# Two transformer layers: block-sparse then differential attention, each with gated MLP

A Trainium2 kernel in Tile, and a series of changes to it. Each change is traced through the code, then its result is given.

Weights are planned as `items` and `units`, fetched by `nc.sync` into tiles of tag `w` (31 slots) in planned order, and handed out by `use` as a high and a low part, so that `mm3` forms each product from three matmuls accumulated in a PSUM bank. `weave` interleaves a generator of attention work with a generator of projection steps: each number the first one yields is the number of projection steps taken there. In the second layer `heads` is a pipeline in which a head passes `scores` and `exps`, then `combine` and `trans`, then `values`, then `finish`, one stage per step, and `finish` writes one of four slices of an `o4` pair. The steps `first` and `second` of `out_proj` multiply those slices with the output weights on `pe`. Data dependencies follow the order in which the code writes and reads a tile, and each tag's slots limit how many of its tiles live at once.

## The inputs

The reference program's inputs, by name, type and shape:

~~~text
x: float32 [1, 256, 1024]
c: float32 [1, 1024]
positions: int32 [1, 256]
ln_mix_g: float32 [2, 1024]
ln_mlp_g: float32 [2, 1024]
w_ada: float32 [2, 1024, 6144]
b_ada: float32 [2, 6144]
w_mlp_in: float32 [2, 1024, 4096]
w_mlp_out: float32 [2, 4096, 1024]
nsa_w_in: float32 [1, 1024, 2608]
nsa_b_gate: float32 [1, 48]
nsa_q_gain: float32 [1, 64]
nsa_k_gain: float32 [1, 3, 64]
nsa_pe_k: float32 [1, 32, 64]
nsa_w_ck1: float32 [1, 2048, 128]
nsa_w_ck2: float32 [1, 128, 64]
nsa_pe_v: float32 [1, 32, 64]
nsa_w_cv1: float32 [1, 2048, 128]
nsa_w_cv2: float32 [1, 128, 64]
nsa_w_out: float32 [1, 1024, 1024]
diff_w_in: float32 [1, 1024, 3072]
diff_q_gain: float32 [1, 64]
diff_k_gain: float32 [1, 64]
diff_lq1: float32 [1, 64]
diff_lk1: float32 [1, 64]
diff_lq2: float32 [1, 64]
diff_lk2: float32 [1, 64]
diff_subln_g: float32 [1, 128]
diff_w_out: float32 [1, 1024, 1024]
~~~

## The kernel

This version passes the check below. Parts that the changes do not touch are left out, as marked.

~~~python
import math
from contextlib import ExitStack
import concourse.bass as bass
import concourse.tile as tile
from concourse import mybir
from concourse._compat import with_exitstack
F32 = mybir.dt.float32
F32R = mybir.dt.float32r
I32 = mybir.dt.int32
AF = mybir.ActivationFunctionType
ALU = mybir.AluOpType
AX = mybir.AxisListType
PSUM = bass.MemoryType.PSUM
P = 128
D = 1024
KT = D // P
S = 256
DFF = 4096
EPS = 1e-6
NEG = -1e30
LAM_INIT = 0.8 - 0.6 * math.exp(-0.3 * 1)
RND = 12582912.0
INV2PI = 0.15915494309189535
PI2 = (6.28125, 0.0019350051879882812, 3.0199157663446334e-07)
HALF_PI = 1.5707963267948966
@with_exitstack
def body(ctx: ExitStack, tc: tile.TileContext, a):
    nc = tc.nc
    vec, act, pool, pe = nc.vector, nc.scalar, nc.gpsimd, nc.tensor
    cp = ctx.enter_context(tc.tile_pool(name="cp", bufs=1))
    wp = ctx.enter_context(tc.tile_pool(name="wp", bufs=1))
    tp = ctx.enter_context(tc.tile_pool(name="tp", bufs=1))
    ap_ = ctx.enter_context(tc.tile_pool(name="ap", bufs=1))
    sp = ctx.enter_context(tc.tile_pool(name="sp", bufs=1))
    pp = ctx.enter_context(tc.tile_pool(name="pp", bufs=1, space=PSUM))
    def bank(tag="tr"):
        return pp.tile([P, 512], F32, name=tag, tag=tag, bufs={"acc": 4, "sc": 2, "tr": 2}[tag])
    def tmp():
        return tp.tile([P, 512], F32, name="t", tag="t", bufs=8)
    def w4(name, dt=F32):
        return wp.tile([P, 1024], dt, name=name, tag="w", bufs=31)
    def q4():
        return w4("q4").rearrange("p (i s) -> p i s", i=4)
    def z4():
        return w4("z4", F32R).rearrange("p (i s) -> p i s", i=4)
    def small(shape, name, bufs=3, dt=F32):
        return sp.tile(shape, dt, name=name, tag=name, bufs=bufs)
    def split(h, l, src):
        act.copy(h, src)
        vec.tensor_tensor(l, src, h.bitcast(F32), op=ALU.subtract)
    def mm3(out, x, w, start, stop):
        pe.matmul(out, x[0], w[0], start=start, stop=False, skip_group_check=True)
        pe.matmul(out, x[0], w[1], start=False, stop=False, skip_group_check=True)
        pe.matmul(out, x[1], w[0], start=False, stop=stop, skip_group_check=True)
    look, ahead_dma = [3], [16]
    items, units = [], []
    pos = {"dma": 0, "unit": 0}
    def k2(r):
        return r.rearrange("p (k n) -> p k n", k=2)
    def k4(r):
        return r.rearrange("p (k n) -> p k n", k=4)
    def whole(r):
        return r
    def plan(*srcs, n=1024):
        items.append(srcs)
        units.append(("w", len(items) - 1, n))
        return len(units) - 1
    def plan_ada(l, c0, fin):
        st = {}
        for k in range(KT):
            items.append([(whole, a["w_ada"][l, k * P : (k + 1) * P, c0 : c0 + 1024])])
            units.append(("a", len(items) - 1, st, k, fin))
    def plan_ada_pe(src, fin):
        for j in range(4):
            items.append(src(j))
        units.append(("p", len(items) - 4, fin))
    def plan_first(j):
        def src(i):
            w = a["w_ada"][0, 256 * i : 256 * i + 256].rearrange("(k p) n -> p k n", p=P)
            return [((lambda r, e=e: k2(r)[:, :, 256 * e : 256 * e + 256]), w[:, :, c0 : c0 + 256])
                    for e, c0 in enumerate((256 * j, D + 256 * j))]
        def fin(acc):
            cs = ada_cols_pe(acc)
            set_shift(0, 0, 2 * j, cs[:, 0:2])
            set_scale(0, 0, 2 * j, cs[:, 2:4])
        plan_ada_pe(src, fin)
    done = {}
    raws = {}
    def issue(n):
        while pos["dma"] < min(len(items), n):
            i = pos["dma"]
            pos["dma"] += 1
            raws[i] = w4("wr")
            for f, src in items[i]:
                nc.sync.dma_start(f(raws[i]), src)
# ... lines 96 to 133 left out
    def done_to(u, hold=None):
        while pos["unit"] <= u:
            do_unit(hold)
    def use(u):
        ahead = 0
        for v in range(u, len(units)):
            if units[v][0] == "w":
                ahead += 1
                if ahead > look[0] - 1:
                    break
            done_to(v)
        h, l = done.pop(u)
        return lambda c, w: (h[:, c : c + w], l[:, c : c + w])
    def weave(side, fill):
        for n in side:
            for _ in range(n or 0):
                next(fill, None)
        for _ in fill:
            pass
    def chain(*gens):
        for g in gens:
            yield from g
    ident = cp.tile([P, P], F32, name="ident")
    consts = cp.tile([P, 384 + 8 + 34 + 8], F32, name="consts")
# ... lines 158 to 162 left out
    NR = 44
# ... lines 164 to 167 left out
    xt = cp.tile([P, 2, D], F32, name="xt")
# ... lines 169 to 182 left out
    nhalf = cp.tile([P, 1], F32, name="nhalf")
    vec.memset(nhalf, -0.5)
    onesP = cp.tile([P, P], F32, name="onesP")
    vec.memset(onesP, 1.0)
    vec.memset(rows, 0.0)
    condz = cp.tile([P, 8, 32], F32, name="condz")
# ... lines 189 to 191 left out
    def rsqrt_mean(ss, w, shape, name):
        m, r, t = (small(shape, name + c) for c in "mrt")
        vec.tensor_scalar(m, ss, 1.0 / w, EPS, op0=ALU.mult, op1=ALU.add)
        act.activation(t, m, AF.Ln)
        act.activation(r, t, AF.Exp, scale=-0.5)
        vec.tensor_tensor(t, r, r, op=ALU.mult)
        vec.tensor_tensor(t, t, m, op=ALU.mult)
        vec.tensor_scalar(t, t, -0.5, 1.5, op0=ALU.mult, op1=ALU.add)
        vec.tensor_tensor(r, r, t, op=ALU.mult)
        return r
# ... lines 202 to 209 left out
    cond = cp.tile([P, 8], F32, name="cond")
# ... lines 211 to 213 left out
    for l in range(2):
        for m in range(2):
            modA[l, m] = cp.tile([P, 8], F32, name=f"mA{l}{m}")
            modB[l, m] = cp.tile([P, 8], F32, name=f"mB{l}{m}")
    gates_row = {}
    def ada_cols_pe(acc):
        bk = bank()
        for b in range(4):
            pe.transpose(bk[:, b * P : (b + 1) * P], acc[:, b * P : (b + 1) * P], ident)
        cs = small([P, 8], "acs", 2)[:, 0:4]
        vec.reduce_sum(cs, bk.rearrange("p (b r s) -> p b r s", b=4, s=32)[:, :, :, 0], axis=AX.X)
        return cs
# ... lines 226 to 239 left out
    def set_shift(l, m, k0, cs):
        n = cs.shape[1]
        b0 = 48 * l + 24 * m + k0
        vec.tensor_tensor(modB[l, m][:, k0 : k0 + n], cs, bcol[:, b0 : b0 + n], op=ALU.add)
    def set_scale(l, m, k0, cs):
        n = cs.shape[1]
        b0 = 48 * l + 24 * m + 8 + k0
        c0 = 96 + 16 * m + 8 * l + k0
        A = modA[l, m][:, k0 : k0 + n]
        vec.tensor_tensor(A, cs, bcol[:, b0 : b0 + n], op=ALU.add)
        vec.scalar_tensor_tensor(A, A, 1.0, bcol[:, c0 : c0 + n], op0=ALU.add, op1=ALU.mult)
    def fin_shift(l, m):
        return lambda acc: set_shift(l, m, 0, ada_cols(acc))
    def fin_scale(l, m):
        return lambda acc: set_scale(l, m, 0, ada_cols(acc))
    def gate_bias(l, m):
        g = cp.tile([P, D], F32, name="g", tag="g", bufs=1)
        c0 = (2 + 3 * m) * D
        nc.gpsimd.dma_start(g, a["b_ada"][l : l + 1, c0 : c0 + D].to_broadcast([P, D]))
        return g
    def gate_half(g, n, acc):
        bk = bank()
        pe.matmul(bk, onesP, acc, start=True, stop=True)
        ns = slice(n * 512, (n + 1) * 512)
        vec.tensor_tensor(g[:, ns], bk, g[:, ns], op=ALU.add)
    def fin_gate(l, m):
        def f(acc):
            g = gate_bias(l, m)
            for n in range(2):
                gate_half(g, n, acc[:, n * 512 : (n + 1) * 512])
            gates_row[l, m] = g
        return f
    def plan_part_pe(l, m, j):
        g = {}
        def src(n):
            c0 = (3 * m + j) * D + 512 * n
            return lambda i: [(k2, a["w_ada"][l, 256 * i : 256 * i + 256, c0 : c0 + 512]
                               .rearrange("(k p) n -> p k n", p=P))]
        def fin(n):
            def f(acc):
                if j < 2:
                    (set_shift, set_scale)[j](l, m, 4 * n, ada_cols_pe(acc))
                    return
                if n == 0:
                    g[0] = gate_bias(l, m)
                gate_half(g[0], n, acc)
                gates_row[l, m] = g[0]
            return f
        return [lambda n=n: plan_ada_pe(src(n), fin(n)) for n in range(2)]
    def plan_part(l, m, j):
        fin = (fin_shift(l, m), fin_scale(l, m), fin_gate(l, m))[j]
        plan_ada(l, (3 * m + j) * D, fin)
    w_in = a["nsa_w_in"].rearrange("o (k p) n -> p (o k) n", p=P)
    w_dif = a["diff_w_in"].rearrange("o (k p) n -> p (o k) n", p=P)
    w_no = a["nsa_w_out"].rearrange("o (f h i d) n -> (o f) h d i n", f=2, h=2, i=4)
    w_do = a["diff_w_out"].rearrange("o (f i p) n -> p (o f) i n", f=2, i=4)
    def plan_rows(src3, c0, parts=((), (), (), ())):
        us = []
        for i in range(4):
            us.append(plan((k2, src3[:, 2 * i : 2 * i + 2, c0 : c0 + 512])))
            for q in parts[i]:
                q()
        return us
    def plan_nsa_out(f, n):
        return [plan(*[((lambda r, h=h: k2(r[64 * h : 64 * h + 64])), w_no[f, h, :, 2 * e : 2 * e + 2, n * 512 : (n + 1) * 512])
                       for h in range(2)]) for e in range(2)]
    def plan_diff_out(f, n):
        return [plan((k2, w_do[:, f, 2 * e : 2 * e + 2, n * 512 : (n + 1) * 512])) for e in range(2)]
    U = {}
    for k in range(KT):
        if k == 0:
            plan_first(0)
            U["first", 0] = len(units) - 1
        U["kv", k] = [plan((lambda r, n=n: r[:, 0:n], w_in[:, k, c0 : c0 + n]), n=n)
                      for c0, n in ((1024, 1024), (2048, 560))]
        if k in (1, 3, 5):
            plan_first((k + 1) // 2)
            U["first", (k + 1) // 2] = len(units) - 1
    U["q", 0] = plan_rows(w_in, 0)
    g1, h2, c2 = (plan_part_pe(0, m, j) for m, j in ((0, 2), (1, 0), (1, 1)))
    U["q", 1] = plan_rows(w_in, 512, ((), g1[0:1], (), g1[1:2]))
    U["o", 0] = plan_nsa_out(0, 0)
    h2[0]()
    h2[1]()
    U["o", 0] += plan_nsa_out(0, 1)
    c2[0]()
    c2[1]()
    U["o", 1] = plan_nsa_out(1, 0) + plan_nsa_out(1, 1)
    def plan_mlp(l, extra):
        w1 = a["w_mlp_in"][l].rearrange("(k p) n -> p k n", p=P)
        w2 = a["w_mlp_out"][l].rearrange("(f p) n -> p f n", p=P)
        NB = DFF // 512
        def up(b):
            for f2 in range(2):
                c0 = b * 512 + f2 * 256
                U["up", l, b, f2] = [plan((k4, w1[:, 4 * e : 4 * e + 4, c0 : c0 + 256])) for e in range(2)]
        def down(b):
            for n in range(2):
                U["dn", l, b, n] = [plan((k2, w2[:, 4 * b + 2 * e : 4 * b + 2 * e + 2, n * 512 : (n + 1) * 512]))
                                    for e in range(2)]
        up(0)
        for b in range(1, NB):
            up(b)
            if extra and b > 1:
                plan_part(*extra.pop(0))
            down(b - 1)
        down(NB - 1)
    plan_mlp(0, [(0, 1, 2), (1, 0, 0), (1, 0, 1), (1, 1, 0)])
    g1, c2 = (plan_part_pe(1, m, j) for m, j in ((0, 2), (1, 1)))
    fills = {1: g1, 2: c2}
    for j, nm in enumerate(("k", "q", "v", "k", "q", "v")):
        c0 = {"q": 0, "k": 1024, "v": 2048}[nm] + 512 * (j // 3)
        U["d" + nm, j // 3] = plan_rows(w_dif, c0, ((), fills[j][0:1], (), fills[j][1:2]) if j in fills else [()] * 4)
    for f in range(2):
        U["do", f] = plan_diff_out(f, 0) + plan_diff_out(f, 1)
    plan_mlp(1, [(1, 1, 2)])
    def sum_sq(t, n, ss):
        act.activation(tmp(), xt[:, t, n * 512 : (n + 1) * 512], AF.Square, accum_out=ss[:, 0, n : n + 1])
        if n == 0:
            vec.tensor_scalar(ss[:, 1, 0:1], ss[:, 0, 0:1], 1.0 / D, EPS, op0=ALU.mult, op1=ALU.add)
        else:
            vec.scalar_tensor_tensor(ss[:, 1, 1:2], ss[:, 0, 1:2], 1.0 / D, ss[:, 1, 0:1], op0=ALU.mult, op1=ALU.add)
    pows = []
    def norm_rows(t, ss):
        r = small([P, 1], "lnr")
        pows.append(pool.tensor_tensor(r, ss[:, 1, 1:2], nhalf, op=ALU.pow))
        xh = [tmp(), tmp()]
        vec.tensor_scalar(xh[0], xt[:, t, 0:512], r, None, op0=ALU.mult)
        act.mul(xh[1], xt[:, t, 512:1024], r)
        return xh
    bcol = cp.tile([P, P], F32, name="bcol")
    hh = ap_.tile([P, KT, S], F32R, name="hh", tag="hh")
    hl = ap_.tile([P, KT, S], F32R, name="hl", tag="hl")
# ... lines 373 to 393 left out
    nc.sync.dma_start(consts, a["consts"][:, 128:])
    issue(ahead_dma[0])
    ctx.enter_context(tc.issue_after(pows[-1].ins))
    for r0, n, src in (
# ... lines 398 to 406 left out
    gbg = cp.tile([P, 128], F32, name="gbg")
    for c0, src in ((0, a["nsa_q_gain"][:, 0:16]), (16, a["nsa_k_gain"][0, 1:2, 0:16]), (32, a["nsa_k_gain"][0, 2:3, 0:16]),
                    (48, a["diff_q_gain"][:, 0:16]), (64, a["diff_k_gain"][:, 0:16]), (80, a["nsa_b_gate"])):
        n = src.shape[1]
        nc.gpsimd.dma_start(gbg[:, c0 : c0 + n], src.to_broadcast([P, n]))
    for j, n in enumerate(("diff_lq1", "diff_lq2", "diff_lk1", "diff_lk2")):
        nc.gpsimd.dma_start(rows[40 + j : 41 + j, 0:64], a[n])
    b_kc, b_vc, b_ks = bank("acc"), bank("acc"), bank("acc")
    b_m = [bank("acc"), bank("sc")]
    b_v = [bank("sc"), bank("tr")]
    def modulate(k):
        hk = hf4[k // 4][:, k % 4]
        i = act.activation(hk, hk, AF.Identity, scale=modA[0, 0][:, k : k + 1], bias=modB[0, 0][:, k : k + 1])
        split(hh[:, k], hl[:, k], hk)
        return i
    def kv_products(k):
        wu = [done.pop(u) for u in U["kv", k]]
        def w_(c, n):
            return tuple(z[:, c % 1024 : c % 1024 + n] for z in wu[c // 1024])
# ... lines 426 to 439 left out
    def rotary():
# ... lines 441 to 452 left out
        trig = cp.tile([P, 2, 2, 8], F32, name="trig")
# ... lines 454 to 457 left out
    def tables():
        cols = cp.tile([P, NR], F32, name="cols")
# ... lines 460 to 468 left out
        grot = cp.tile([P, 5], F32, name="grot")
# ... lines 470 to 473 left out
        csg = cp.tile([P, 5, 2, 2, 2, 8], F32, name="csg")
# ... lines 475 to 487 left out
    for k in range(KT):
        g = kv_products(k)
        if k % 2 == 0:
# ... lines 491 to 493 left out
            if k == 4:
                cols, bg, pe2, gq_full, gk0, subg, grot, csg = tables()
            next(g)
            next(g)
            if k < 6:
                done_to(U["first", k // 2 + 1], held)
        elif k < 7:
            next(g)
            held.pop()()
            next(g)
            modulate(k + 1)
            done_to(U["kv", k + 1][-1])
            modulate(k + 2)
        else:
            done_to(U["q", 0][1])
            next(g)
            next(g)
    startup.close()
    ctx.enter_context(tc.issue_after(ld_i.ins))
    def rope(q, j, t, nh):
        q2 = q[:, :, 0:16].rearrange("p h (r f) -> p h r f", r=2)
        A = small([P, 8, 2, 8], "ropeA", 1)[:, 0:nh]
        B = small([P, 8, 2, 8], "ropeB", 1)[:, 0:nh]
        for o, cs in ((A, 0), (B, 1)):
            vec.tensor_tensor(o, q2, csg[:, j, cs, t][:, None, :, :].to_broadcast([P, nh, 2, 8]), op=ALU.mult)
        vec.tensor_tensor(q[:, :, 0:8], A[:, :, 0], B[:, :, 1], op=ALU.subtract)
        vec.tensor_tensor(q[:, :, 8:16], A[:, :, 1], B[:, :, 0], op=ALU.add)
    def head_norms(blocks, j, nh, finish, perm=False, plain=None, fill=1):
        n = nh * 64
        rs, qs = [], []
        for b in blocks:
            sq = tmp()[:, 0:n]
            act.activation(sq, b, AF.Square)
            ss = small([P, 8], "hns")[:, 0:nh]
            vec.reduce_sum(ss, sq.rearrange("p (h d) -> p h d", d=64), axis=AX.X)
            rs.append(rsqrt_mean(ss, 64, [P, nh], f"hn{nh}"))
        yield fill
        for b, r in zip(blocks, rs):
            q = small([P, 512], "qn", 2)[:, 0:n]
            qh, src = (z.rearrange("p (h d) -> p h d", d=64) for z in (q, b))
            if perm:
                for h in range(2):
                    vec.tensor_tensor(qh.rearrange("p (i h) d -> p h i d", h=2)[:, h], src[:, 4 * h : 4 * h + 4],
                                      r[:, 4 * h : 4 * h + 4, None].to_broadcast([P, 4, 64]), op=ALU.mult)
            else:
                vec.tensor_tensor(qh, src, r[:, :, None].to_broadcast([P, nh, 64]), op=ALU.mult)
            qs.append(q)
        yield fill
        if plain is not None:
            for t, q in enumerate(qs):
                bk = bank()
                for i in range(n // P):
                    pe.transpose(bk[:, i * P : (i + 1) * P], q[:, i * P : (i + 1) * P], ident)
                plain(t, bk)
        for t, q in enumerate(qs):
            rope(q.rearrange("p (h d) -> p h d", d=64), j, t, nh)
        yield fill
        for t, q in enumerate(qs):
            bk = bank()
            for i in range(n // P):
                pe.transpose(bk[:, i * P : (i + 1) * P], q[:, i * P : (i + 1) * P], ident)
            finish(t, bk)
    def new_kz():
        k = w4("kz").rearrange("p (g h s) -> p g h s", g=2, h=2)
        for h in range(2):
            pool.memset(k[64 * (1 - h) : 64 * (1 - h) + 64, :, h], 0.0)
        return k
    def to_kz(j, kzs):
        def f(t, bk):
            for i, k in enumerate(kzs):
                for h in range(2):
                    ps_ = slice(64 * h, 64 * h + 64)
                    vec.tensor_scalar(k[ps_, :, h, t * P : (t + 1) * P],
                                      bk[ps_, 2 * i * P : (2 * i + 2) * P].rearrange("p (g s) -> p g s", g=2),
                                      grot[ps_, j : j + 1], None, op0=ALU.mult)
        return f
    def to_q4(dst, gain):
        def f(t, bk):
            act.activation(dst[:, :, t * P : (t + 1) * P], bk.rearrange("p (i s) -> p i s", i=4), AF.Copy, scale=gain)
        return f
    def proj_first(us):
        bks = [bank("acc") for _ in range(2)]
        ws = [use(u) for u in us]
        for t in range(2):
            ts = slice(t * P, (t + 1) * P)
            for k in range(KT):
                mm3(bks[t], (hh[:, k, ts], hl[:, k, ts]), ws[k // 2](k % 2 * 512, 512), k == 0, k == KT - 1)
        return bks
    def proj_rows(us):
        bks = [bank("acc") for _ in range(2)]
        def steps():
            for e, u in enumerate(us):
                w = use(u)
                for k2 in range(2):
                    k = 2 * e + k2
                    for t in range(2):
                        ts = slice(t * P, (t + 1) * P)
                        mm3(bks[t], (hh[:, k, ts], hl[:, k, ts]), w(k2 * 512, 512), k == 0, k == KT - 1)
                yield
        return bks, steps()
    kz = [new_kz() for _ in range(2)]
    vt = [w4("vt") for _ in range(2)]
    vcp = [v[:, 512:1024].rearrange("p (g i d) -> p g i d", g=2, i=4) for v in vt]
    gates = cp.tile([P, 2, 16, 3], F32, name="gates")
    gcmp = cp.tile([P, 2, 16], F32, name="gcmp")
    kcbd = cp.tile([P, 2, 2, 16], F32, name="kcbd")
    pool.memset(kcbd, 0.0)
    kc2 = []
    for bk in (b_kc, b_vc):
        c2 = tmp().rearrange("p (g j) -> p g j", g=4)
        for gp in range(2):
            for h in range(2):
                for par in range(2):
                    src = bk[64 * h : 64 * h + 64, gp * S : gp * S + S].rearrange("p (j r) -> p r j", r=2)[:, par]
                    (act.copy if par else vec.tensor_copy)(c2[64 * par : 64 * par + 64, 2 * gp + h], src)
        kc2.append(c2)
    for br in range(2):
        for t in range(2):
            vps = b_m[t][:, 0:256] if br == 0 else b_v[t][:, 0:256]
            act.copy(vt[t][:, 256 * br : 256 * br + 256], vps)
    def kv_post():
        yield from head_norms([b_ks[:, 0:256], b_ks[:, 256:512]], 1, 4, to_kz(1, kz[0:1]))
        yield from head_norms([b_m[0][:, 256:512], b_m[1][:, 256:512]], 2, 4, to_kz(2, kz[1:2]))
        for t in range(2):
            gz = small([P, 48], "gz", 2)
            vec.tensor_tensor(gz, b_v[t][:, 256:304], bg, op=ALU.add)
            act.activation(gz, gz, AF.Exp, scale=-1.0)
            vec.tensor_scalar(gz, gz, 1.0, None, op0=ALU.add)
            vec.reciprocal(gates[:, t].rearrange("p h j -> p (h j)"), gz)
            vec.tensor_scalar(gcmp[:, t], gates[:, t, :, 0], rowm[:, t : t + 1], None, op0=ALU.mult)
        yield 0
    def compress():
        hb = bank()
        for kv in range(2):
            z = w4("z").rearrange("p (m g c) -> p m g c", m=16, g=4)
            pool.memset(z[:, :, :, 15], 0.0)
            for mh in range(2):
                for g in range(4):
                    vec.tensor_tensor(z[:, 8 * mh : 8 * mh + 8, g, 0:15],
                                      kc2[kv][:, g, 8 * mh : 8 * mh + 120].rearrange("p (c m) -> p m c", m=8),
                                      pe2[kv][:, 8 * mh : 8 * mh + 8][:, :, None].to_broadcast([P, 8, 15]), op=ALU.add)
            zs.append(z)
            yield 0
        for m in range(16):
            for kv in range(2):
# ... lines 639 to 685 left out
    def cmp_branch(hf, qC):
        bk = bank()
        for i in range(4):
            pe.matmul(bk[32 * i : 32 * i + 32, 0:256], kcbd[:, hf].rearrange("p h c -> p (h c)"), qC[:, i], start=True,
                      stop=True, skip_group_check=True, tile_position=(0, 32 * i))
        sT = tmp()[:, 0:256]
        act.copy(sT, bk[:, 0:256])
        bk = bank()
        for t in range(2):
            pe.transpose(bk[:, t * P : (t + 1) * P], sT[:, t * P : (t + 1) * P], ident)
        sc = tmp()[:, 0:256].rearrange("p (t e c) -> p t e c", t=2, e=8)
        bv = bk[:, 0:256].rearrange("p (t e c) -> p t e c", t=2, e=8)
        mx = small([P, 2, 8], "cmx", 2)
        for t in range(2):
            vec.tensor_tensor(sc[:, t], bv[:, t], mcmp[:, t][:, None, :].to_broadcast([P, 8, 16]), op=ALU.add)
        vec.reduce_max(mx, sc, axis=AX.X)
        vec.tensor_tensor(sc, sc, mx[:, :, :, None].to_broadcast([P, 2, 8, 16]), op=ALU.subtract)
        act.activation(sc, sc, AF.Exp, scale=0.125)
        sm = small([P, 2, 8], "csm", 2)
        vec.reduce_sum(sm, sc, axis=AX.X)
        vec.reciprocal(sm, sm)
        gv = gcmp[:, :, 8 * hf : 8 * hf + 8].rearrange("p t (h i) -> p t i h", h=2)
        smv = sm.rearrange("p t (i h) -> p t i h", h=2)
        for t in range(2):
            vec.tensor_tensor(smv[:, t], smv[:, t], gv[:, t], op=ALU.mult)
        vec.tensor_tensor(sc, sc, sm[:, :, :, None].to_broadcast([P, 2, 8, 16]), op=ALU.mult)
        yield 1 - hf
        bk = bank()
        for t in range(2):
            pe.transpose(bk[:, t * P : (t + 1) * P], sc[:, t].rearrange("p e c -> p (e c)"), ident)
        pc = small([P, S], "pcT", 2)
        act.copy(pc, bk[:, 0:256])
        pcs[hf] = pc
    pcs = {}
    T2 = ((0, slice(0, 128)), (1, slice(128, 384)))
    def score_banks(q, k):
        p0, p1 = bank("sc"), bank("sc")
        pe.matmul(p0[:, 0:256], q[:, 0:P], k[:, :, 0:P], start=True, stop=True)
        pe.matmul(p1, q[:, P:S], k, start=True, stop=True)
        return p0, p1
    def mask_max(bks, pr, mx):
        for t, (bk, w, m) in enumerate(zip(bks, (P, S), (cmask[:, P:], cmask))):
            for h in range(2):
                vec.tensor_tensor_reduce(pr[:, h, T2[t][1]], bk[:, h * w : (h + 1) * w], m, 1.0, -3e38, ALU.add, ALU.max,
                                         mx(h, t))
    class Pair:
        def __init__(s, hf, i, qT):
            s.hf, s.i, s.qT = hf, i, qT
            s.mx, s.nb, s.sm = (small([P, 2, 2, 2], n) for n in ("mx", "nb", "sm"))
            s.pr = ap_.tile([P, 2, 2, 384], F32, name="pr", tag="pr", bufs=2)
            s.pts = {}
        def scores(s, br):
            mask_max(score_banks(s.qT[:, s.i], kz[br][:, s.hf]), s.pr[:, br],
                     lambda h, t: s.mx[:, br, h, t : t + 1])
            vec.tensor_scalar(s.nb[:, br], s.mx[:, br], -0.125, None, op0=ALU.mult)
        def exps(s, br):
            for h in range(2):
                for t, sl in T2:
                    act.activation(s.pr[:, br, h, sl], s.pr[:, br, h, sl], AF.Exp, scale=0.125,
                                   bias=s.nb[:, br, h, t : t + 1], accum_out=s.sm[:, br, h, t : t + 1])
        def norms(s, br):
            vec.reciprocal(s.sm[:, br], s.sm[:, br])
            a0 = 8 * s.hf + s.i
            vec.tensor_tensor(s.sm[:, br], s.sm[:, br],
                              gates[:, :, a0 : a0 + 5 : 4, 1 + br].rearrange("p t h -> p h t"), op=ALU.mult)
        def scale(s, br, h):
            for t, sl in T2:
                vec.tensor_scalar(s.pr[:, br, h, sl], s.pr[:, br, h, sl], s.sm[:, br, h, t : t + 1], None, op0=ALU.mult)
        def trans(s, br, h):
            tb = bank()
            for e in range(3):
                pe.transpose(tb[:, e * P : (e + 1) * P], s.pr[:, br, h, e * P : (e + 1) * P], ident)
            pt = small([P, 384], "pT", 4)
            act.copy(pt, tb[:, 0:384])
            s.pts[br, h] = pt
        def values(s, oh, ol):
            ob = bank()
            g0 = 2 * s.hf
            for br in range(2):
                for h in range(2):
                    vs = slice(256 * br + 64 * (g0 + h), 256 * br + 64 * (g0 + h) + 64)
                    pe.matmul(ob[64 * h : 64 * h + 64, 0:256], vt[0][:, vs], s.pts[br, h][:, 0:256], start=br == 0,
                              stop=False, skip_group_check=True)
                for h in range(2):
                    vs = slice(256 * br + 64 * (g0 + h), 256 * br + 64 * (g0 + h) + 64)
                    pe.matmul(ob[64 * h : 64 * h + 64, P:S], vt[1][:, vs], s.pts[br, h][:, 256:384], start=False,
                              stop=False, skip_group_check=True)
            for h in range(2):
                pe.matmul(ob[64 * h : 64 * h + 64, 0:256], vcp[s.hf][:, h, s.i], pcs[s.hf], start=False, stop=True,
                          skip_group_check=True)
            split(oh[:, s.i], ol[:, s.i], ob[:, 0:256])
    def pairs(hf, qT, prev=None):
        for i in range(4):
            cur = Pair(hf, i, qT)
            cur.scores(0)
            yield 0
            if prev is not None:
                for h in range(2):
                    prev.scale(0, h)
                    prev.trans(0, h)
            cur.scores(1)
            cur.exps(0)
            yield 1 if hf == 0 or i > 0 else 0
            if prev is not None:
                for h in range(2):
                    prev.scale(1, h)
                    prev.trans(1, h)
                yield 0
                prev.values(*o4[prev.hf])
            cur.exps(1)
            cur.norms(0)
            cur.norms(1)
            prev = cur
        left.append(prev)
    def drain(prev):
        yield 1
        for br in range(2):
            for h in range(2):
                prev.scale(br, h)
                prev.trans(br, h)
        yield 1
        prev.values(*o4[prev.hf])
    left = []
    def out_proj(o, us0, us1, g, l, m):
        bks = [[bank("acc") for _ in range(2)] for _ in range(2)]
        def one(f, n, e, w, t):
            for i in (2 * e, 2 * e + 1):
                ts = slice(t * P, (t + 1) * P)
                mm3(bks[t][n], (o[f][0][:, i, ts], o[f][1][:, i, ts]), w((i - 2 * e) * 512, 512), f == 0 and i == 0,
                    f == 1 and i == 3)
        def first():
            for n in range(2):
                for e in range(2):
                    w = use(us0[2 * n + e])
                    for t in range(2):
                        one(0, n, e, w, t)
                    yield
        def second():
            ws = [use(u) for u in us1]
            for t in range(2):
                for n in range(2):
                    for e in range(2):
                        one(1, n, e, ws[2 * n + e], t)
                    yield t, n
        return bks, first(), second()
    def residual(t, n, bk, g):
        ns = slice(n * 512, (n + 1) * 512)
        y = tmp()
        vec.tensor_tensor(y, bk, g[:, ns], op=ALU.mult)
        vec.tensor_tensor(xt[:, t, ns], xt[:, t, ns], y, op=ALU.add)
    def prenorm(l, m, t, ss):
        xh = norm_rows(t, ss)
        ts = slice(t * P, (t + 1) * P)
        for q in range(2):
            bk = bank()
# ... lines 841 to 843 left out
            for j in range(4):
                k = 4 * q + j
                act.activation(h4[:, j], bk[:, j * P : (j + 1) * P], AF.Identity, scale=modA[l, m][:, k : k + 1],
                               bias=modB[l, m][:, k : k + 1])
            qs = slice(4 * q, 4 * q + 4)
            vec.tensor_copy(hh[:, qs, ts], h4)
            vec.tensor_tensor(hl[:, qs, ts], h4, hh[:, qs, ts].bitcast(F32), op=ALU.subtract)
    def sublayer_end(steps, bks, g, l, m):
        for t, n in steps:
            if n == 0:
                ss = small([P, 2, 2], "lnss")
            residual(t, n, bks[t][n], gates_row[g])
            sum_sq(t, n, ss)
            if n == 1:
                prenorm(l, m, t, ss)
    def mlp(l):
        NB = DFF // 512
        hid = {}
        acc = [[bank("acc") for _ in range(2)] for _ in range(2)]
        def relu2(bk):
            r = tmp()
            act.activation(r, bk, AF.Relu)
            s2 = tmp()
            act.activation(s2, r, AF.Square)
            return s2
        def up_first(zh, zl):
            ws = [[use(u) for u in U["up", l, 0, f2]] for f2 in range(2)]
            for t in range(2):
                ts = slice(t * P, (t + 1) * P)
# ... lines 873 to 882 left out
        def up(b):
            zh, zl = z4(), z4()
            if b:
                bks = [bank("sc") for _ in range(2)]
            if b == 0:
                up_first(zh, zl)
            else:
                for f2 in range(2):
                    for e, u in enumerate(U["up", l, b, f2]):
                        w = use(u)
                        for k4_ in range(4):
                            k = 4 * e + k4_
                            for f in range(2):
                                mm3(bks[f2][:, f * S : (f + 1) * S], w(k4_ * 256 + f * P, P), (hh[:, k], hl[:, k]),
                                    k == 0 and f == 0, k == KT - 1)
                    fs = slice(2 * f2, 2 * f2 + 2)
                    split(zh[:, fs].rearrange("p f s -> p (f s)"), zl[:, fs].rearrange("p f s -> p (f s)"),
                          relu2(bks[f2]))
            hid[b] = (zh, zl)
        def down_part(b, zs, t, n, e, w):
            ts = slice(t * P, (t + 1) * P)
            for f in (2 * e, 2 * e + 1):
                mm3(acc[t][n], (zs[0][:, f, ts], zs[1][:, f, ts]), w((f - 2 * e) * 512, 512), b == 0 and f == 0,
                    b == NB - 1 and f == 3)
        def down(b):
            zs = hid.pop(b)
            for n in range(2):
                for e, u in enumerate(U["dn", l, b, n]):
                    w = use(u)
                    for t in range(2):
                        down_part(b, zs, t, n, e, w)
        def last():
            zs = hid.pop(NB - 1)
            ws = [[use(u) for u in U["dn", l, NB - 1, n]] for n in range(2)]
            for t in range(2):
                for n in range(2):
                    for e in range(2):
                        down_part(NB - 1, zs, t, n, e, ws[n][e])
                    yield t, n
        look[0], ahead_dma[0] = 6, 14
        up(0)
        for b in range(1, NB):
            up(b)
            down(b - 1)
        return acc, last()
    look[0], ahead_dma[0] = 4, 10
    bq0, g0 = proj_rows(U["q", 0])
    weave(chain(kv_post(), compress()), g0)
    o4 = [(z4(), z4()) for _ in range(2)]
    bq1, g1 = proj_rows(U["q", 1])
    qT0, qC0 = q4(), q4()
    weave(chain(head_norms(bq0, 0, 8, to_q4(qT0, grot[:, 0:1]), True, to_q4(qC0, gq_full)), cmp_branch(0, qC0),
                pairs(0, qT0)), g1)
    qT1, qC1 = q4(), q4()
    bks, first, second = out_proj(o4, U["o", 0], U["o", 1], None, 0, 1)
    weave(chain(head_norms(bq1, 0, 8, to_q4(qT1, grot[:, 0:1]), True, to_q4(qC1, gq_full), 0), cmp_branch(1, qC1),
                pairs(1, qT1, left.pop()), (x for _ in range(1) for x in drain(left.pop()))), first)
    sublayer_end(second, bks, (0, 0), 0, 1)
    acc, last = mlp(0)
    sublayer_end(last, acc, (0, 1), 1, 0)
    look[0], ahead_dma[0] = 5, 10
    o4 = [(z4(), z4()) for _ in range(2)]
    lp = small([64, 2], "lp", 1)
    vec.tensor_tensor(lp, cols[0:64, 40:42], cols[0:64, 42:44], op=ALU.mult)
    lps = bank()
    pe.matmul(lps[:, 0:2], onesP[0:64, :], lp, start=True, stop=True)
    le = small([P, 2], "le", 1)
    act.activation(le, lps[:, 0:2], AF.Exp)
    nlam = cp.tile([P, 1], F32, name="nlam")
    vec.tensor_tensor(nlam, le[:, 0:1], le[:, 1:2], op=ALU.subtract)
    vec.tensor_scalar(nlam, nlam, LAM_INIT, -1.0, op0=ALU.add, op1=ALU.mult)
    class Head:
        def __init__(s, h, qT):
            s.h, s.i, s.qT = h, h % 4, qT
            s.mx, s.nb, s.sm = (small([P, 2, 2], n) for n in ("dmx", "dnb", "dsm"))
            s.pr = ap_.tile([P, 2, 2, 384], F32, name="pr", tag="pr", bufs=2)[:, 0]
        def scores(s):
            mask_max(score_banks(s.qT[:, s.i], kz[s.h // 2][:, s.h % 2]), s.pr, lambda c, t: s.mx[:, t, c : c + 1])
            vec.tensor_scalar(s.nb, s.mx, -0.125, None, op0=ALU.mult)
        def exps(s):
            for c in range(2):
                for t, sl in T2:
                    act.activation(s.pr[:, c, sl], s.pr[:, c, sl], AF.Exp, scale=0.125, bias=s.nb[:, t, c : c + 1],
                                   accum_out=s.sm[:, t, c : c + 1])
        def combine(s):
            vec.reciprocal(s.sm, s.sm)
            vec.tensor_scalar(s.sm[:, :, 1], s.sm[:, :, 1], nlam, None, op0=ALU.mult)
            for t, sl in T2:
                vec.tensor_scalar(s.pr[:, 0, sl], s.pr[:, 0, sl], s.sm[:, t, 0:1], None, op0=ALU.mult)
                vec.scalar_tensor_tensor(s.pr[:, 0, sl], s.pr[:, 1, sl], s.sm[:, t, 1:2], s.pr[:, 0, sl],
                                         op0=ALU.mult, op1=ALU.add)
        def trans(s):
            tb = bank()
            for e in range(3):
                pe.transpose(tb[:, e * P : (e + 1) * P], s.pr[:, 0, e * P : (e + 1) * P], ident)
            s.pt = small([P, 384], "pT", 4)
            act.copy(s.pt, tb[:, 0:384])
        def values(s):
            ob = bank()
            hs = slice(s.h * P, (s.h + 1) * P)
            pe.matmul(ob[:, 0:P], s.pt[:, 0:P], vt[0][:, hs], start=True, stop=True)
            pe.matmul(ob[:, P:S], s.pt[:, P : 2 * P], vt[0][:, hs], start=True, stop=False)
            pe.matmul(ob[:, P:S], s.pt[:, 2 * P : 3 * P], vt[1][:, hs], start=False, stop=True)
            sq = tmp()[:, 0:P]
            ss = small([P, 2], "dss")
            for t in range(2):
                act.activation(sq, ob[:, t * P : (t + 1) * P], AF.Square, accum_out=ss[:, t : t + 1])
            r = rsqrt_mean(ss, 128, [P, 2], "dn")
            s.on = small([P, 512], "qn", 2)[:, 0:256].rearrange("p (t d) -> p t d", t=2)
            for t in range(2):
                vec.tensor_scalar(s.on[:, t], ob[:, t * P : (t + 1) * P], r[:, t : t + 1], None, op0=ALU.mult)
        def finish(s):
            bk = bank()
            for t in range(2):
                pe.transpose(bk[:, t * P : (t + 1) * P], s.on[:, t], ident)
            oh, ol = (z[:, s.i] for z in o4[s.h // 4])
            act.activation(oh, bk[:, 0:256], AF.Copy, scale=subg)
            vec.scalar_tensor_tensor(ol, bk[:, 0:256], subg, oh.bitcast(F32), op0=ALU.mult, op1=ALU.subtract)
    def heads(hs, qT, fill):
        live = []
        for h in list(hs) + [None] * 3:
            live.insert(0, Head(h, qT) if h is not None else None)
            del live[4:]
            c = live + [None] * (4 - len(live))
            if c[0]:
                c[0].scores()
            if c[1]:
                c[1].combine()
                c[1].trans()
            if c[0]:
                c[0].exps()
            yield fill
            if c[3]:
                c[3].finish()
            if c[2]:
                c[2].values()
    def v_evac(j, bks):
        for t in range(2):
            act.copy(vt[t][:, 512 * j : 512 * j + 512], bks[t])
        yield 0
    kz = [new_kz() for _ in range(4)]
    vt = [w4("vt") for _ in range(2)]
    bk0 = proj_first(U["dk", 0])
    bq0, gq = proj_rows(U["dq", 0])
    weave(head_norms(bk0, 4, 8, to_kz(4, kz[0:2])), gq)
    bv0, gv = proj_rows(U["dv", 0])
    qT0 = q4()
    weave(head_norms(bq0, 3, 8, to_q4(qT0, grot[:, 3:4])), gv)
    bk1, gk = proj_rows(U["dk", 1])
    weave(v_evac(0, bv0), gk)
    bq1, gq = proj_rows(U["dq", 1])
    bq1s = bq1
    weave(chain(head_norms(bk1, 4, 8, to_kz(4, kz[2:4])), heads(range(0, 2), qT0, 1)), gq)
    bv1, gv = proj_rows(U["dv", 1])
    qT1 = q4()
    weave(chain(head_norms(bq1, 3, 8, to_q4(qT1, grot[:, 3:4])), heads(range(2, 4), qT0, 1)), gv)
    bks, first, second = out_proj(o4, U["do", 0], U["do", 1], None, 1, 1)
    weave(chain(v_evac(1, bv1), heads(range(4, 8), qT1, 1)), first)
    sublayer_end(second, bks, (1, 0), 1, 1)
    acc, last = mlp(1)
    ov = a["out"].rearrange("o (t p) d -> p (o t) d", p=P)
    for t, n in last:
        residual(t, n, acc[t][n], gates_row[1, 1])
        ns = slice(n * 512, (n + 1) * 512)
        nc.sync.dma_start(ov[:, t, ns], xt[:, t, ns])
def shape_constants():
    import numpy as np
    c = np.zeros((P, 512 + 8 + 34 + 8), np.float32)
    c[:, 0:128] = np.eye(P)
    p = np.arange(P)
    c[:, 256:384] = np.where(p[None, :] <= p[:, None], 0.0, NEG)
    c[:, 384:512] = (p[None, :] // 64) == (p[:, None] // 64)
    c[:, 512:520] = np.float32(500000.0) ** (-np.arange(0, 16, 2, dtype=np.float32) / np.float32(16))
    for t in range(2):
        tok = t * P + p
        for j in range(16):
# ... lines 1059 to 1064 left out
_INS = ['x', 'c', 'positions', 'ln_mix_g', 'ln_mlp_g', 'w_ada', 'b_ada', 'w_mlp_in', 'w_mlp_out', 'nsa_w_in',
# ... lines 1066 to 1068 left out
def kernel(**inputs):
    import numpy as np
    import concourse.bacc as bacc
    from concourse.bass_utils import run_bass_kernel_spmd
    nc = bacc.Bacc("TRN2", target_bir_lowering=False, num_devices=1)
    arrays, args = {}, {}
    def add(name, arr):
        arrays[f"in_{name}_dram"] = arr
        args[name] = nc.dram_tensor(f"in_{name}_dram", arr.shape, mybir.dt.from_np(arr.dtype),
                                    kind="ExternalInput").ap()
# ... lines 1079 to 1081 left out
    args["out"] = nc.dram_tensor("out_0_dram", (1, S, D), F32, kind="ExternalOutput").ap()
# ... lines 1083 to 1087 left out
~~~

## The check

Each version is built for the chip and then run in the instruction-level simulator with its race detector on. The run must end, and the outputs must be finite and agree with the reference within bounds. A version can fail by a data race (a PSUM bank conflict among them), a semaphore race, a deadlock, NaN or inf, wrong values, a read of memory that it has not written, or a refusal by the build. The simulator fills memory that was never written with NaN and refuses most reads of bytes that still belong to an earlier tile. Tile gives a tile its slot at its first write; tiles of one tag take their slots in the order in which the code first writes them, while other ready work may be reordered; a deadlock over slots is found when the kernel is built.

## Change 1, to the kernel above

~~~diff
--- before.py
+++ after.py
@@ -303,8 +303,8 @@
     def plan_nsa_out(f, n):
         return [plan(*[((lambda r, h=h: k2(r[64 * h : 64 * h + 64])), w_no[f, h, :, 2 * e : 2 * e + 2, n * 512 : (n + 1) * 512])
                        for h in range(2)]) for e in range(2)]
-    def plan_diff_out(f, n):
-        return [plan((k2, w_do[:, f, 2 * e : 2 * e + 2, n * 512 : (n + 1) * 512])) for e in range(2)]
+    def plan_diff_out(f, n, e):
+        return plan((k2, w_do[:, f, 2 * e : 2 * e + 2, n * 512 : (n + 1) * 512]))
     U = {}
     for k in range(KT):
         if k == 0:
@@ -350,8 +350,8 @@
     for j, nm in enumerate(("k", "q", "v", "k", "q", "v")):
         c0 = {"q": 0, "k": 1024, "v": 2048}[nm] + 512 * (j // 3)
         U["d" + nm, j // 3] = plan_rows(w_dif, c0, ((), fills[j][0:1], (), fills[j][1:2]) if j in fills else [()] * 4)
-    for f in range(2):
-        U["do", f] = plan_diff_out(f, 0) + plan_diff_out(f, 1)
+    U["do", 0] = [plan_diff_out(0, n, e) for e in range(2) for n in range(2)]
+    U["do", 1] = [plan_diff_out(1, n, e) for n in range(2) for e in range(2)]
     plan_mlp(1, [(1, 1, 2)])
     def sum_sq(t, n, ss):
         act.activation(tmp(), xt[:, t, n * 512 : (n + 1) * 512], AF.Square, accum_out=ss[:, 0, n : n + 1])
@@ -563,9 +563,9 @@
             for i, k in enumerate(kzs):
                 for h in range(2):
                     ps_ = slice(64 * h, 64 * h + 64)
-                    vec.tensor_scalar(k[ps_, :, h, t * P : (t + 1) * P],
-                                      bk[ps_, 2 * i * P : (2 * i + 2) * P].rearrange("p (g s) -> p g s", g=2),
-                                      grot[ps_, j : j + 1], None, op0=ALU.mult)
+                    act.activation(k[ps_, :, h, t * P : (t + 1) * P],
+                                   bk[ps_, 2 * i * P : (2 * i + 2) * P].rearrange("p (g s) -> p g s", g=2), AF.Copy,
+                                   scale=grot[ps_, j : j + 1])
         return f
     def to_q4(dst, gain):
         def f(t, bk):
@@ -806,7 +806,7 @@
         yield 1
         prev.values(*o4[prev.hf])
     left = []
-    def out_proj(o, us0, us1, g, l, m):
+    def out_proj(o, us0, us1, by_n=True):
         bks = [[bank("acc") for _ in range(2)] for _ in range(2)]
         def one(f, n, e, w, t):
             for i in (2 * e, 2 * e + 1):
@@ -934,7 +934,7 @@
     weave(chain(head_norms(bq0, 0, 8, to_q4(qT0, grot[:, 0:1]), True, to_q4(qC0, gq_full)), cmp_branch(0, qC0),
                 pairs(0, qT0)), g1)
     qT1, qC1 = q4(), q4()
-    bks, first, second = out_proj(o4, U["o", 0], U["o", 1], None, 0, 1)
+    bks, first, second = out_proj(o4, U["o", 0], U["o", 1])
     weave(chain(head_norms(bq1, 0, 8, to_q4(qT1, grot[:, 0:1]), True, to_q4(qC1, gq_full), 0), cmp_branch(1, qC1),
                 pairs(1, qT1, left.pop()), (x for _ in range(1) for x in drain(left.pop()))), first)
     sublayer_end(second, bks, (0, 0), 0, 1)
@@ -998,10 +998,10 @@
             oh, ol = (z[:, s.i] for z in o4[s.h // 4])
             act.activation(oh, bk[:, 0:256], AF.Copy, scale=subg)
             vec.scalar_tensor_tensor(ol, bk[:, 0:256], subg, oh.bitcast(F32), op0=ALU.mult, op1=ALU.subtract)
-    def heads(hs, qT, fill):
+    def heads(qTs):
         live = []
-        for h in list(hs) + [None] * 3:
-            live.insert(0, Head(h, qT) if h is not None else None)
+        for h in list(range(8)) + [None] * 3:
+            live.insert(0, Head(h, qTs[h // 4]) if h is not None else None)
             del live[4:]
             c = live + [None] * (4 - len(live))
             if c[0]:
@@ -1011,11 +1011,16 @@
                 c[1].trans()
             if c[0]:
                 c[0].exps()
-            yield fill
+            yield 1
             if c[3]:
                 c[3].finish()
             if c[2]:
                 c[2].values()
+    def take(g, n):
+        for _ in range(n):
+            f = next(g, None)
+            if f is not None:
+                yield f
     def v_evac(j, bks):
         for t in range(2):
             act.copy(vt[t][:, 512 * j : 512 * j + 512], bks[t])
@@ -1028,16 +1033,17 @@
     bv0, gv = proj_rows(U["dv", 0])
     qT0 = q4()
     weave(head_norms(bq0, 3, 8, to_q4(qT0, grot[:, 3:4])), gv)
+    qTs = [qT0]
+    hd = heads(qTs)
     bk1, gk = proj_rows(U["dk", 1])
-    weave(v_evac(0, bv0), gk)
+    weave(chain(v_evac(0, bv0), take(hd, 2)), gk)
     bq1, gq = proj_rows(U["dq", 1])
-    bq1s = bq1
-    weave(chain(head_norms(bk1, 4, 8, to_kz(4, kz[2:4])), heads(range(0, 2), qT0, 1)), gq)
+    weave(chain(head_norms(bk1, 4, 8, to_kz(4, kz[2:4])), take(hd, 2)), gq)
     bv1, gv = proj_rows(U["dv", 1])
-    qT1 = q4()
-    weave(chain(head_norms(bq1, 3, 8, to_q4(qT1, grot[:, 3:4])), heads(range(2, 4), qT0, 1)), gv)
-    bks, first, second = out_proj(o4, U["do", 0], U["do", 1], None, 1, 1)
-    weave(chain(v_evac(1, bv1), heads(range(4, 8), qT1, 1)), first)
+    qTs.append(q4())
+    weave(chain(head_norms(bq1, 3, 8, to_q4(qTs[1], grot[:, 3:4])), take(hd, 2)), gv)
+    bks, first, second = out_proj(o4, U["do", 0], U["do", 1], False)
+    weave(chain(v_evac(1, bv1), take(hd, 9)), first)
     sublayer_end(second, bks, (1, 0), 1, 1)
     acc, last = mlp(1)
     ov = a["out"].rearrange("o (t p) d -> p (o t) d", p=P)
~~~

The change plans `U["do", 0]` with `e` outermost, gives `out_proj` an unused `by_n` argument, moves `to_kz` to `act`, and runs all second-layer heads from one generator `hd` in shares. Two things are to be checked: whether each unit `first` takes as `us0[2 * n + e]` holds the weights of that `n` and `e`, and whether the two `qn` slots suffice where `head_norms` runs between shares of `hd`.

`U["do", 0]` is now built with `for e in range(2) for n in range(2)`, so its four units are (n, e) = (0, 0), (1, 0), (0, 1), (1, 1). `first` still loops `n` outside `e` and takes `us0[2 * n + e]`; `by_n` is read nowhere. Indices 0 and 3 match. For `n = 0`, `e = 1` index 1 holds the weights of (1, 0), and for `n = 1`, `e = 0` index 2 holds those of (0, 1). So `bks[t][0]` adds slices 2 and 3 times rows for slices 0 and 1 and columns 512 to 1023, and `bks[t][1]` adds slices 0 and 1 times rows and columns of the other half.

`head_norms(bq1, ...)` comes after four calls of `hd`, when head 0 has run `values` but not `finish`: its `s.on` holds one `qn` slot, and the two tiles of `head_norms` can take the other in turn, since the first is read last by its own transposes. Slots decide when a tile may be written, never which unit `first` multiplies by.

Every tile read is written and finite; the second layer's projection is simply wrong.

Verdict: it gives wrong values.

Result: the version gave wrong values.

~~~text
output 0 (1, 256, 1024): relative error 6.547e-01 (under 2e-2 is asked for); farthest at (0, 64, 48): 71.36705017089844 for -128.28790283203125
~~~

## Change 2, to the kernel above

This one passes the check and is taken as given; some later changes start from it.

~~~diff
--- before.py
+++ after.py
@@ -303,8 +303,8 @@
     def plan_nsa_out(f, n):
         return [plan(*[((lambda r, h=h: k2(r[64 * h : 64 * h + 64])), w_no[f, h, :, 2 * e : 2 * e + 2, n * 512 : (n + 1) * 512])
                        for h in range(2)]) for e in range(2)]
-    def plan_diff_out(f, n):
-        return [plan((k2, w_do[:, f, 2 * e : 2 * e + 2, n * 512 : (n + 1) * 512])) for e in range(2)]
+    def plan_diff_out(f, n, e):
+        return plan((k2, w_do[:, f, 2 * e : 2 * e + 2, n * 512 : (n + 1) * 512]))
     U = {}
     for k in range(KT):
         if k == 0:
@@ -350,8 +350,8 @@
     for j, nm in enumerate(("k", "q", "v", "k", "q", "v")):
         c0 = {"q": 0, "k": 1024, "v": 2048}[nm] + 512 * (j // 3)
         U["d" + nm, j // 3] = plan_rows(w_dif, c0, ((), fills[j][0:1], (), fills[j][1:2]) if j in fills else [()] * 4)
-    for f in range(2):
-        U["do", f] = plan_diff_out(f, 0) + plan_diff_out(f, 1)
+    U["do", 0] = [plan_diff_out(0, n, e) for e in range(2) for n in range(2)]
+    U["do", 1] = [plan_diff_out(1, n, e) for n in range(2) for e in range(2)]
     plan_mlp(1, [(1, 1, 2)])
     def sum_sq(t, n, ss):
         act.activation(tmp(), xt[:, t, n * 512 : (n + 1) * 512], AF.Square, accum_out=ss[:, 0, n : n + 1])
@@ -563,9 +563,9 @@
             for i, k in enumerate(kzs):
                 for h in range(2):
                     ps_ = slice(64 * h, 64 * h + 64)
-                    vec.tensor_scalar(k[ps_, :, h, t * P : (t + 1) * P],
-                                      bk[ps_, 2 * i * P : (2 * i + 2) * P].rearrange("p (g s) -> p g s", g=2),
-                                      grot[ps_, j : j + 1], None, op0=ALU.mult)
+                    act.activation(k[ps_, :, h, t * P : (t + 1) * P],
+                                   bk[ps_, 2 * i * P : (2 * i + 2) * P].rearrange("p (g s) -> p g s", g=2), AF.Copy,
+                                   scale=grot[ps_, j : j + 1])
         return f
     def to_q4(dst, gain):
         def f(t, bk):
@@ -806,7 +806,7 @@
         yield 1
         prev.values(*o4[prev.hf])
     left = []
-    def out_proj(o, us0, us1, g, l, m):
+    def out_proj(o, us0, us1, by_n=True):
         bks = [[bank("acc") for _ in range(2)] for _ in range(2)]
         def one(f, n, e, w, t):
             for i in (2 * e, 2 * e + 1):
@@ -814,12 +814,12 @@
                 mm3(bks[t][n], (o[f][0][:, i, ts], o[f][1][:, i, ts]), w((i - 2 * e) * 512, 512), f == 0 and i == 0,
                     f == 1 and i == 3)
         def first():
-            for n in range(2):
-                for e in range(2):
-                    w = use(us0[2 * n + e])
-                    for t in range(2):
-                        one(0, n, e, w, t)
-                    yield
+            for j, u in enumerate(us0):
+                n, e = (j // 2, j % 2) if by_n else (j % 2, j // 2)
+                w = use(u)
+                for t in range(2):
+                    one(0, n, e, w, t)
+                yield
         def second():
             ws = [use(u) for u in us1]
             for t in range(2):
@@ -934,7 +934,7 @@
     weave(chain(head_norms(bq0, 0, 8, to_q4(qT0, grot[:, 0:1]), True, to_q4(qC0, gq_full)), cmp_branch(0, qC0),
                 pairs(0, qT0)), g1)
     qT1, qC1 = q4(), q4()
-    bks, first, second = out_proj(o4, U["o", 0], U["o", 1], None, 0, 1)
+    bks, first, second = out_proj(o4, U["o", 0], U["o", 1])
     weave(chain(head_norms(bq1, 0, 8, to_q4(qT1, grot[:, 0:1]), True, to_q4(qC1, gq_full), 0), cmp_branch(1, qC1),
                 pairs(1, qT1, left.pop()), (x for _ in range(1) for x in drain(left.pop()))), first)
     sublayer_end(second, bks, (0, 0), 0, 1)
@@ -998,10 +998,10 @@
             oh, ol = (z[:, s.i] for z in o4[s.h // 4])
             act.activation(oh, bk[:, 0:256], AF.Copy, scale=subg)
             vec.scalar_tensor_tensor(ol, bk[:, 0:256], subg, oh.bitcast(F32), op0=ALU.mult, op1=ALU.subtract)
-    def heads(hs, qT, fill):
+    def heads(qTs):
         live = []
-        for h in list(hs) + [None] * 3:
-            live.insert(0, Head(h, qT) if h is not None else None)
+        for h in list(range(8)) + [None] * 3:
+            live.insert(0, Head(h, qTs[h // 4]) if h is not None else None)
             del live[4:]
             c = live + [None] * (4 - len(live))
             if c[0]:
@@ -1011,11 +1011,16 @@
                 c[1].trans()
             if c[0]:
                 c[0].exps()
-            yield fill
+            yield 1
             if c[3]:
                 c[3].finish()
             if c[2]:
                 c[2].values()
+    def take(g, n):
+        for _ in range(n):
+            f = next(g, None)
+            if f is not None:
+                yield f
     def v_evac(j, bks):
         for t in range(2):
             act.copy(vt[t][:, 512 * j : 512 * j + 512], bks[t])
@@ -1028,16 +1033,17 @@
     bv0, gv = proj_rows(U["dv", 0])
     qT0 = q4()
     weave(head_norms(bq0, 3, 8, to_q4(qT0, grot[:, 3:4])), gv)
+    qTs = [qT0]
+    hd = heads(qTs)
     bk1, gk = proj_rows(U["dk", 1])
-    weave(v_evac(0, bv0), gk)
+    weave(chain(v_evac(0, bv0), take(hd, 2)), gk)
     bq1, gq = proj_rows(U["dq", 1])
-    bq1s = bq1
-    weave(chain(head_norms(bk1, 4, 8, to_kz(4, kz[2:4])), heads(range(0, 2), qT0, 1)), gq)
+    weave(chain(head_norms(bk1, 4, 8, to_kz(4, kz[2:4])), take(hd, 2)), gq)
     bv1, gv = proj_rows(U["dv", 1])
-    qT1 = q4()
-    weave(chain(head_norms(bq1, 3, 8, to_q4(qT1, grot[:, 3:4])), heads(range(2, 4), qT0, 1)), gv)
-    bks, first, second = out_proj(o4, U["do", 0], U["do", 1], None, 1, 1)
-    weave(chain(v_evac(1, bv1), heads(range(4, 8), qT1, 1)), first)
+    qTs.append(q4())
+    weave(chain(head_norms(bq1, 3, 8, to_q4(qTs[1], grot[:, 3:4])), take(hd, 2)), gv)
+    bks, first, second = out_proj(o4, U["do", 0], U["do", 1], False)
+    weave(chain(v_evac(1, bv1), take(hd, 9)), first)
     sublayer_end(second, bks, (1, 0), 1, 1)
     acc, last = mlp(1)
     ov = a["out"].rearrange("o (t p) d -> p (o t) d", p=P)
~~~

## Change 3, on top of change 2

~~~diff
--- before.py
+++ after.py
@@ -303,8 +303,8 @@
     def plan_nsa_out(f, n):
         return [plan(*[((lambda r, h=h: k2(r[64 * h : 64 * h + 64])), w_no[f, h, :, 2 * e : 2 * e + 2, n * 512 : (n + 1) * 512])
                        for h in range(2)]) for e in range(2)]
-    def plan_diff_out(f, n, e):
-        return plan((k2, w_do[:, f, 2 * e : 2 * e + 2, n * 512 : (n + 1) * 512]))
+    def plan_diff_out(f, n):
+        return [plan((k2, w_do[:, f, 2 * e : 2 * e + 2, n * 512 : (n + 1) * 512])) for e in range(2)]
     U = {}
     for k in range(KT):
         if k == 0:
@@ -350,8 +350,8 @@
     for j, nm in enumerate(("k", "q", "v", "k", "q", "v")):
         c0 = {"q": 0, "k": 1024, "v": 2048}[nm] + 512 * (j // 3)
         U["d" + nm, j // 3] = plan_rows(w_dif, c0, ((), fills[j][0:1], (), fills[j][1:2]) if j in fills else [()] * 4)
-    U["do", 0] = [plan_diff_out(0, n, e) for e in range(2) for n in range(2)]
-    U["do", 1] = [plan_diff_out(1, n, e) for n in range(2) for e in range(2)]
+    for f in range(2):
+        U["do", f] = plan_diff_out(f, 0) + plan_diff_out(f, 1)
     plan_mlp(1, [(1, 1, 2)])
     def sum_sq(t, n, ss):
         act.activation(tmp(), xt[:, t, n * 512 : (n + 1) * 512], AF.Square, accum_out=ss[:, 0, n : n + 1])
@@ -806,7 +806,7 @@
         yield 1
         prev.values(*o4[prev.hf])
     left = []
-    def out_proj(o, us0, us1, by_n=True):
+    def out_proj(o, us0, us1, g, l, m):
         bks = [[bank("acc") for _ in range(2)] for _ in range(2)]
         def one(f, n, e, w, t):
             for i in (2 * e, 2 * e + 1):
@@ -814,12 +814,12 @@
                 mm3(bks[t][n], (o[f][0][:, i, ts], o[f][1][:, i, ts]), w((i - 2 * e) * 512, 512), f == 0 and i == 0,
                     f == 1 and i == 3)
         def first():
-            for j, u in enumerate(us0):
-                n, e = (j // 2, j % 2) if by_n else (j % 2, j // 2)
-                w = use(u)
-                for t in range(2):
-                    one(0, n, e, w, t)
-                yield
+            for n in range(2):
+                for e in range(2):
+                    w = use(us0[2 * n + e])
+                    for t in range(2):
+                        one(0, n, e, w, t)
+                    yield
         def second():
             ws = [use(u) for u in us1]
             for t in range(2):
@@ -934,7 +934,7 @@
     weave(chain(head_norms(bq0, 0, 8, to_q4(qT0, grot[:, 0:1]), True, to_q4(qC0, gq_full)), cmp_branch(0, qC0),
                 pairs(0, qT0)), g1)
     qT1, qC1 = q4(), q4()
-    bks, first, second = out_proj(o4, U["o", 0], U["o", 1])
+    bks, first, second = out_proj(o4, U["o", 0], U["o", 1], None, 0, 1)
     weave(chain(head_norms(bq1, 0, 8, to_q4(qT1, grot[:, 0:1]), True, to_q4(qC1, gq_full), 0), cmp_branch(1, qC1),
                 pairs(1, qT1, left.pop()), (x for _ in range(1) for x in drain(left.pop()))), first)
     sublayer_end(second, bks, (0, 0), 0, 1)
@@ -1036,13 +1036,13 @@
     qTs = [qT0]
     hd = heads(qTs)
     bk1, gk = proj_rows(U["dk", 1])
-    weave(chain(v_evac(0, bv0), take(hd, 2)), gk)
+    weave(chain(v_evac(0, bv0), take(hd, 1)), gk)
     bq1, gq = proj_rows(U["dq", 1])
     weave(chain(head_norms(bk1, 4, 8, to_kz(4, kz[2:4])), take(hd, 2)), gq)
     bv1, gv = proj_rows(U["dv", 1])
     qTs.append(q4())
-    weave(chain(head_norms(bq1, 3, 8, to_q4(qTs[1], grot[:, 3:4])), take(hd, 2)), gv)
-    bks, first, second = out_proj(o4, U["do", 0], U["do", 1], False)
+    weave(chain(head_norms(bq1, 3, 8, to_q4(qTs[1], grot[:, 3:4])), take(hd, 1)), gv)
+    bks, first, second = out_proj(o4, U["do", 0], U["do", 1], None, 1, 1)
     weave(chain(v_evac(1, bv1), take(hd, 9)), first)
     sublayer_end(second, bks, (1, 0), 1, 1)
     acc, last = mlp(1)
~~~

The change restores the output projection's `n`-outermost order in planning and in `first`, and shortens the first and third shares of `hd` from two steps to one. Two things are to be checked: whether no `qn` tile of a head is still awaiting `finish` when `head_norms` needs both slots, and whether `finish` has written both `o4[0]` slices that each step of `first` reads.

Shares of one and two make three calls of `hd` before `head_norms(bq1, ...)`. A head takes its `qn` tile in `values`, and `c[2].values()` for head 0 stands behind the `yield 1` of `h = 2`, so it runs on the fourth call. The last `qn` tiles before `head_norms(bq1, ...)` belong to `head_norms(bk1, ...)`, whose own transposes read them last. Both slots come free; this place holds.

The third share makes the fourth call, and `v_evac` yields 0. The fifth call runs `finish` of head 0 and `values` of head 1, then yields 1, and `weave` takes the step `n = 0`, `e = 0` of `first`. There `one` reads `o[f][0][:, i, ts]` for `i` 0 and 1. Slice 1 is written by `finish` of head 1, on the sixth call. The read stands first in the code, so the write waits for the read.

`o4[0][0]` got its `w` slot when head 0 wrote slice 0. `plan_mlp(0, ...)` alone sent 96 planned items, 64 of them MLP weights, through 31 slots, so slice 1 still holds an earlier tile's bytes when the matmul reads it.

Verdict: it reads memory that it has not written, or goes out of bounds.

Result: the version read memory that it had not written, or went out of bounds.

~~~text
RuntimeError: Attempt to read data for sbuf tensor z4_4378 (id: 727) accessed memory that's potentially conflicting with
  - wl_4982 (line 41, id: 858)
~~~

## Change 4, to the kernel above

This one passes the check and is taken as given; a later change starts from it.

~~~diff
--- before.py
+++ after.py
@@ -940,7 +940,7 @@
     sublayer_end(second, bks, (0, 0), 0, 1)
     acc, last = mlp(0)
     sublayer_end(last, acc, (0, 1), 1, 0)
-    look[0], ahead_dma[0] = 5, 10
+    look[0], ahead_dma[0] = 5, 8
     o4 = [(z4(), z4()) for _ in range(2)]
     lp = small([64, 2], "lp", 1)
     vec.tensor_tensor(lp, cols[0:64, 40:42], cols[0:64, 42:44], op=ALU.mult)
~~~

## Change 5, on top of change 2

~~~diff
--- before.py
+++ after.py
@@ -563,9 +563,9 @@
             for i, k in enumerate(kzs):
                 for h in range(2):
                     ps_ = slice(64 * h, 64 * h + 64)
-                    act.activation(k[ps_, :, h, t * P : (t + 1) * P],
-                                   bk[ps_, 2 * i * P : (2 * i + 2) * P].rearrange("p (g s) -> p g s", g=2), AF.Copy,
-                                   scale=grot[ps_, j : j + 1])
+                    vec.tensor_scalar(k[ps_, :, h, t * P : (t + 1) * P],
+                                      bk[ps_, 2 * i * P : (2 * i + 2) * P].rearrange("p (g s) -> p g s", g=2),
+                                      grot[ps_, j : j + 1], None, op0=ALU.mult)
         return f
     def to_q4(dst, gain):
         def f(t, bk):
~~~

The change moves the scaled copy in `to_kz` from `act.activation` back to `vec.tensor_scalar`, leaving the shared `hd` generator and the projection order alone. Two things are to be checked: whether each half of `kz` gets the same `grot`-scaled values before `score_banks` reads it, and whether the `tr` banks and the two `qn` slots can still be freed in order with that work on `vec`.

`to_kz` serves two calls in `kv_post` and those on `bk0` and `bk1`. For each `kz` and `t` the two writes cover partitions 0 to 63 and 64 to 127, with input, output and `grot` on the same `ps_`; `new_kz` zeroes the other halves. `ALU.mult` by `grot` is the product that `AF.Copy` with `scale` forms, and the Trainium skill's page "PSUM — Partial Sum Buffer" allows VectorE one tensor input from PSUM, here `bk`. Heads 0 to 3 read `kz[0:2]`, filled before `hd` exists; head 4 reads `kz[2]` on the fifth call of `hd`, after `head_norms(bk1, ...)`. Every read follows its write in the code.

The moved instruction takes no slot: `bk` got its `tr` slot from the transposes, `kz` its `w` slot from `pool.memset`. It waits for the transposes and `grot`, then releases `bk`. `qn` tiles are released by `pe.transpose`. Two calls of `hd` precede `head_norms(bk1, ...)`, so no head holds a `qn` slot there. At `head_norms(bq1, ...)` head 0 holds one slot from the fourth call, and the two tiles can take the other in turn, the first being read last by its own transposes; that call ends in `to_q4`, on `act`, untouched here. No wait on either tag is added.

Verdict: it passes the check.

Result: the version passed the check.

## Change 6, on top of change 4

~~~diff
--- before.py
+++ after.py
@@ -563,9 +563,9 @@
             for i, k in enumerate(kzs):
                 for h in range(2):
                     ps_ = slice(64 * h, 64 * h + 64)
-                    vec.tensor_scalar(k[ps_, :, h, t * P : (t + 1) * P],
-                                      bk[ps_, 2 * i * P : (2 * i + 2) * P].rearrange("p (g s) -> p g s", g=2),
-                                      grot[ps_, j : j + 1], None, op0=ALU.mult)
+                    act.activation(k[ps_, :, h, t * P : (t + 1) * P],
+                                   bk[ps_, 2 * i * P : (2 * i + 2) * P].rearrange("p (g s) -> p g s", g=2), AF.Copy,
+                                   scale=grot[ps_, j : j + 1])
         return f
     def to_q4(dst, gain):
         def f(t, bk):
@@ -998,10 +998,10 @@
             oh, ol = (z[:, s.i] for z in o4[s.h // 4])
             act.activation(oh, bk[:, 0:256], AF.Copy, scale=subg)
             vec.scalar_tensor_tensor(ol, bk[:, 0:256], subg, oh.bitcast(F32), op0=ALU.mult, op1=ALU.subtract)
-    def heads(hs, qT, fill):
+    def heads(qTs):
         live = []
-        for h in list(hs) + [None] * 3:
-            live.insert(0, Head(h, qT) if h is not None else None)
+        for h in list(range(8)) + [None] * 3:
+            live.insert(0, Head(h, qTs[h // 4]) if h is not None else None)
             del live[4:]
             c = live + [None] * (4 - len(live))
             if c[0]:
@@ -1011,11 +1011,16 @@
                 c[1].trans()
             if c[0]:
                 c[0].exps()
-            yield fill
+            yield 1
             if c[3]:
                 c[3].finish()
             if c[2]:
                 c[2].values()
+    def take(g, n):
+        for _ in range(n):
+            f = next(g, None)
+            if f is not None:
+                yield f
     def v_evac(j, bks):
         for t in range(2):
             act.copy(vt[t][:, 512 * j : 512 * j + 512], bks[t])
@@ -1028,16 +1033,17 @@
     bv0, gv = proj_rows(U["dv", 0])
     qT0 = q4()
     weave(head_norms(bq0, 3, 8, to_q4(qT0, grot[:, 3:4])), gv)
+    qTs = [qT0]
+    hd = heads(qTs)
     bk1, gk = proj_rows(U["dk", 1])
-    weave(v_evac(0, bv0), gk)
+    weave(chain(v_evac(0, bv0), take(hd, 1)), gk)
     bq1, gq = proj_rows(U["dq", 1])
-    bq1s = bq1
-    weave(chain(head_norms(bk1, 4, 8, to_kz(4, kz[2:4])), heads(range(0, 2), qT0, 1)), gq)
+    weave(chain(head_norms(bk1, 4, 8, to_kz(4, kz[2:4])), take(hd, 2)), gq)
     bv1, gv = proj_rows(U["dv", 1])
-    qT1 = q4()
-    weave(chain(head_norms(bq1, 3, 8, to_q4(qT1, grot[:, 3:4])), heads(range(2, 4), qT0, 1)), gv)
+    qTs.append(q4())
+    weave(chain(head_norms(bq1, 3, 8, to_q4(qTs[1], grot[:, 3:4])), take(hd, 1)), gv)
     bks, first, second = out_proj(o4, U["do", 0], U["do", 1], None, 1, 1)
-    weave(chain(v_evac(1, bv1), heads(range(4, 8), qT1, 1)), first)
+    weave(chain(v_evac(1, bv1), take(hd, 9)), first)
     sublayer_end(second, bks, (1, 0), 1, 1)
     acc, last = mlp(1)
     ov = a["out"].rearrange("o (t p) d -> p (o t) d", p=P)
~~~

The change moves `to_kz` to `act` and runs all second-layer heads from one generator `hd`, in shares of one, two, one and the rest, with `out_proj` unchanged. Two things are to be checked: whether each step of `first` reads only `o4[0]` slices that `finish` has already written, and whether `head_norms` gets both `qn` slots without waiting on a head whose `finish` comes later.

One generator makes head j's `values` run on call j + 4 of `hd` and its `finish` on call j + 5, because both stand behind the `yield 1`. Shares of one, two and one use four calls before the last `weave`. There `v_evac` yields 0, and the fifth call runs `finish` of head 0, then yields 1. `weave` now takes the step `n = 0`, `e = 0` of `first`, whose `one` reads slices `i` 0 and 1 of `o4[0]`. Only slice 0 is written; slice 1 follows on call six, and since its write comes later in the code it waits for this read. The next step, `e = 1`, asks for slices 2 and 3 after call six, while they come on calls seven and eight.

`head_norms(bq1, ...)` runs after three calls, before the first `values`, so no head holds a `qn` slot and both are available.

`o4[0][0]` received a reused `w` slot at head 0's write of slice 0. The matmul on `i = 1` therefore reads columns that still belong to the slot's earlier tile.

Verdict: it reads memory that it has not written, or goes out of bounds.

Result: the version read memory that it had not written, or went out of bounds.

~~~text
RuntimeError: Attempt to read data for sbuf tensor z4_4378 (id: 727) accessed memory that's potentially conflicting with
  - wl_4956 (line 41, id: 851)
~~~
